# A change to a kernel

A Trainium2 kernel in Tile. Each change is traced through the code before it is run; then its result is given, and at the end why.

## The inputs

From the reference program:

~~~python
D_MODEL = 1024
BATCH = 1
SEQ = 1024
DEPTH = 1
CHUNK = 64
Q_BLOCK = 128
MAX_STREAM_OFFSET = 65536
LRU_WIDTH = D_MODEL
LRU_BLOCKS = 8
CONV_WIDTH = 4
LRU_C = 8.0
ATTN_HEADS = 8
ATTN_HEAD_DIM = D_MODEL // (2 * ATTN_HEADS)
ATTN_V_DIM = 2 * ATTN_HEAD_DIM
ATTN_QK_WIDTH = ATTN_HEADS * 2 * ATTN_HEAD_DIM
ATTN_WIDTH = ATTN_HEADS * ATTN_V_DIM
ROPE_THETA = 500000.0
ROT_DIMS = ATTN_HEAD_DIM // 4
MEM_TOKENS = 256
MEM_HEADS = 4
MEM_HEAD_DIM = 128
MEM_WIDTH = MEM_HEADS * MEM_HEAD_DIM
N_GROUPS = 4
EXPERTS_PER_GROUP = 8
N_EXPERTS = N_GROUPS * EXPERTS_PER_GROUP
TOP_K = 2
EXPERT_FF = 512
EXPERT_BLOCK = 128
IN_WIDTHS = (LRU_WIDTH, LRU_WIDTH, ATTN_QK_WIDTH, ATTN_QK_WIDTH, ATTN_WIDTH, D_MODEL, D_MODEL)
EPS = 1e-6
NEG_INF = -1e30
kernel_name = "hybrid_rglru_diffattn_hiermoe_block"
~~~

## The kernel

This version passes the check below. Parts that the changes do not touch are left out, as marked.

~~~python
import math
from contextlib import ExitStack
import numpy as np
import concourse.bass as bass
import concourse.tile as tile
from concourse import mybir
from concourse._compat import with_exitstack
from concourse.masks import make_identity
F32 = mybir.dt.float32
F32R = mybir.dt.float32r
BF = mybir.dt.bfloat16
I32 = mybir.dt.int32
AF = mybir.ActivationFunctionType
OP = mybir.AluOpType
AX = mybir.AxisListType
PSUM = bass.MemoryType.PSUM
T = 1024
D = 1024
P = 128
NB = T // P
NH = 8
NE = 32
MT = 256
CAP = 96
EPS = 1e-6
NEG = -1e30
INV_FREQ = [math.exp(float(np.float32(-math.log(500000.0)) * np.float32(i) / np.float32(8))) for i in range(8)]
LAMBDA_INIT = 0.2
C_NMIX, C_NMEM = 0, 8
C_CW = 16
C_CB, C_BA, C_BX, C_LAM = 48, 56, 64, 72
C_QN, C_KN, C_SUB, C_CQ, C_CK, C_BR = 80, 81, 82, 83, 84, 85
NVEC = 86
R_GC, R_GS, R_L = 0, 64, 128
NROW = 384
class Weights:
    def __init__(self, nc, tc, pool, pieces):
        self.nc, self.tc, self.pool, self.pieces = nc, tc, pool, pieces
        self.raw, self.hl, self.h_ins, self.dma = {}, {}, [], []
        self.flying = 0
        self.loaded = self.split = self.used = 0
        self.load_ahead, self.split_ahead = 2, 2
        self.anchor, self.want, self.last, self.floor = None, False, None, None
    def after(self, ins, to, sync=False):
        self.tc.add_manual_dep(
            ins.ins, to.ins.name,
            mybir.DependencyInfo(mybir.DependencyClass.Sync if sync else mybir.DependencyClass.NoSync,
                                 mybir.DependencyReason.DATA),
            reason="bound the run-ahead of the weight stream")
    def load(self):
        while self.loaded < min(len(self.pieces), self.split + self.load_ahead):
            i = self.loaded
            t = self.pool.tile([P, 1024], F32, tag="s", name=f"wraw{i}")
# ... lines 54 to 64 left out
    def split_one(self):
        nc, i = self.nc, self.split
        if i >= self.loaded:
            self.load_ahead = max(self.load_ahead, 1)
            self.load()
        raw = self.raw.pop(i)
        h = self.pool.tile([P, 1024], F32R, tag="s", name=f"wh{i}")
        l = self.pool.tile([P, 1024], F32R, tag="s", name=f"wl{i}")
        ins = nc.scalar.activation(h, raw, AF.Copy)
        if self.anchor is not None:
            self.after(ins, self.anchor)
        self.h_ins.append(ins)
        nc.vector.tensor_sub(l, raw, h.bitcast(F32))
        self.hl[i] = (h, l)
        self.split += 1
        self.load()
    def prefetch(self, n):
        self.floor, self.load_ahead = self.last, n
        self.load()
    def seen(self, ins):
        self.last = ins
        if self.want:
            self.anchor, self.want = ins, False
    def tick(self, n=100):
        self.load()
        for _ in range(n):
            if self.split < min(len(self.pieces), self.used + self.split_ahead):
                self.split_one()
    def take(self, n=1):
        while self.split < self.used + n:
            self.split_one()
        r = [self.hl.pop(self.used + j) for j in range(n)]
        self.used += n
        self.want = True
        return r
@with_exitstack
def block_kernel(ctx, tc, a):
    nc = tc.nc
    NS = 51
    cp = ctx.enter_context(tc.tile_pool(name="cp", bufs=1))
    S = ctx.enter_context(tc.tile_pool(name="S", bufs=NS))
    sm = ctx.enter_context(tc.tile_pool(name="sm", bufs=4))
    GB = 0
    pb1 = ctx.enter_context(tc.tile_pool(name="pb1", bufs=4 - GB, space=PSUM))
    if GB:
        pbg = ctx.enter_context(tc.tile_pool(name="pbg", bufs=GB, space=PSUM))
    pb2 = ctx.enter_context(tc.tile_pool(name="pb2", bufs=2, space=PSUM))
    dp = ctx.enter_context(tc.tile_pool(name="dp", bufs=1, space=bass.MemoryType.DRAM))
    V, A, G, E = nc.vector, nc.scalar, nc.gpsimd, nc.tensor
    def slot(name, dt=F32, shape=(P, 1024)):
        return S.tile(list(shape), dt, tag="s", name=name)
    def bank(name, dt=F32, shape=(P, 512)):
        return pb1.tile(list(shape), dt, tag="b1", name=name)
    def bank2(name, dt=F32, shape=(P, 1024)):
        return pb2.tile(list(shape), dt, tag="b2", name=name)
    def f(x):
        return x.bitcast(F32)
    def mm3(out, lh, ll, rh, rl, start, stop):
        W.seen(E.matmul(out, lh, rh, start=start, stop=False))
        E.matmul(out, lh, rl, start=False, stop=False)
        E.matmul(out, ll, rh, start=False, stop=stop)
# ... lines 126 to 130 left out
    for kind, i in order:
        src = wqk if kind == "qk" else wv
        pieces += [src[i, 0], src[i, 1]]
    pieces += [wcm[24 + j] for j in range(8)] + [wcm[16 + j] for j in range(8)]
    EARLY = [1, 4]
    for c in EARLY:
        pieces += [wcm[c], wcm[8 + c]]
    LSEQ = ("I00 I01 I02 G00 X00 G01 I10 I11 X01 G10 X02 I20 X03 I12 G11 G20 X10 I21 I22 X11 X12 G21 "
            "X13 I30 X20 I31 I32 X21 G30 X22 G31 X23 I40 X30 I41 X31 I42 G40 X32 mr G41 X33 I50 X40 "
            "I51 X41 I52 G50 X42 G51 X43 I60 X50 I61 X51 I62 G60 X52 mk G61 X53 I70 X60 I71 X61 s2 "
            "I72 G70 X62 G71 mv o X70 X71 X63 X72 mt X73 ").split()
    for op in LSEQ:
        if op[0] == "I" and op[2] == "0" and int(op[1]) not in EARLY:
# ... lines 144 to 159 left out
    W = Weights(nc, tc, S, pieces)
    x_t = []
    for tb in range(NB):
# ... lines 163 to 166 left out
            W.load()
    vec = cp.tile([P, NVEC], F32, name="vec")
    nc.gpsimd.dma_start(vec, a["vec"])
    rowt = slot("row")
    row = rowt[:, 0:NROW]
    nc.gpsimd.dma_start(row, a["row"].to_broadcast([P, NROW]))
    posi = cp.tile([P, NB], I32, name="posi")
    nc.gpsimd.dma_start(posi, a["pos"])
    ident = cp.tile([P, P], F32, name="ident")
    make_identity(nc, ident)
    negh = cp.tile([P, 16], F32, name="negh")
    G.memset(negh, -0.5)
    ebase = cp.tile([P, 8], F32, name="ebase")
    G.memset(ebase, math.e)
    ones1 = cp.tile([P, 1], F32, name="ones1")
    G.memset(ones1, 1.0)
    def rstd_of(ss, n, cnt, name):
        t = sm.tile([P, 16], F32, tag="rs0", name=name + "m")
        r = sm.tile([P, 16], F32, tag="rs1", name=name + "r")
        G.tensor_scalar(t[:, :n], ss, 1.0 / cnt, EPS, op0=OP.mult, op1=OP.add)
        G.tensor_tensor(r[:, :n], t[:, :n], negh[:, :n], op=OP.pow)
        return r
    def sumsq(src, name, junk=None):
        junk = slot(name + "j", BF) if junk is None else junk
        ss = sm.tile([P, 16], F32, tag="ss", name=name + "s")
        A.activation(junk, src, AF.Square, accum_out=ss[:, 0:1])
        return ss
    def norm_rows(src, dst, name):
        ss = sumsq(src, name)
        r = rstd_of(ss[:, 0:1], 1, D, name)
        V.tensor_scalar(dst, src, r[:, 0:1], None, op0=OP.mult)
    def transposed(srcs, gain, dst_h, dst_l, name, nk=8):
        n = len(srcs) * P
        for k in range(nk):
            ps = bank(f"{name}p{k}")
            for j, s in enumerate(srcs):
                E.transpose(ps[:, j * P:(j + 1) * P], s[:, k * P:(k + 1) * P], ident)
            h, l = dst_h(k), dst_l(k)
            A.activation(h, ps[:, :n], AF.Copy, scale=gain[:, k:k + 1])
            V.scalar_tensor_tensor(l, ps[:, :n], gain[:, k:k + 1], f(h), op0=OP.mult, op1=OP.subtract)
    for tb in range(4):
        norm_rows(x_t[tb], x_t[tb], f"n1_{tb}")
    hH = [slot(f"hH{k}", F32R) for k in range(8)]
    hL = [slot(f"hL{k}", F32R) for k in range(8)]
    gmix = vec[:, C_NMIX:C_NMIX + 8]
    W.tick(2)
    transposed(x_t[0:4], gmix, lambda k: hH[k][:, 0:512], lambda k: hL[k][:, 0:512], "t1a")
    for tb in range(4, 8):
        norm_rows(x_t[tb], x_t[tb], f"n1_{tb}")
    def second_half():
        transposed(x_t[4:8], gmix, lambda k: hH[k][:, 512:], lambda k: hL[k][:, 512:], "t1b")
# ... lines 218 to 221 left out
    for _ in range(5):
# ... lines 223 to 233 left out
    MAGIC = 12582912.0
    V.tensor_scalar(kk, ang, 1.0 / (2 * math.pi), MAGIC, op0=OP.mult, op1=OP.add)
    V.tensor_scalar(kk, kk, MAGIC, None, op0=OP.subtract)
# ... lines 237 to 244 left out
    V.tensor_tensor(ab, ab, ang, op=OP.max)
# ... lines 246 to 248 left out
    for src, dst, off in ((cs, ropeC, R_GC), (sn, ropeS, R_GS)):
# ... lines 250 to 258 left out
    neglam = cp.tile([P, 1], F32, name="neglam")
    V.tensor_sub(lam2[:, 4:5], lam2[:, 3:4], lam2[:, 2:3])
    V.tensor_scalar(neglam, lam2[:, 4:5], -LAMBDA_INIT, None, op0=OP.add)
    gq = cp.tile([P, 2], F32, name="gq")
# ... lines 263 to 266 left out
    gsub = cp.tile([P, 1], F32, name="gsub")
    V.tensor_scalar(gsub, vec[:, C_SUB:C_SUB + 1], 1.0 - LAMBDA_INIT, None, op0=OP.mult)
    qk_d = [dp.tile([2, P, T], F32, name=f"qk_d{h}") for h in range(NH)]
    v_d = [dp.tile([2, P, 2, 512], F32, name=f"v_d{i}") for i in range(NH // 2)]
    def split(src, h, l):
        A.activation(h, src, AF.Copy)
        V.tensor_tensor(l, src, f(h), op=OP.subtract)
    def tm_proj(w, half, name):
        ps = bank2(name, F32, (P, 4, 256))
        for j in range(4):
            c = slice((4 * half + j) * P, (4 * half + j) * P + P)
            for k in range(8):
                wh, wl = (x[:, (k % 4) * 256:(k % 4) * 256 + 256] for x in w[k // 4])
                mm3(ps[:, j, :], hH[k][:, c], hL[k][:, c], wh, wl, k == 0, k == 7)
            if j % 2 == 1:
                W.tick()
            if j == 1:
                yield 5.2
        return ps
    def qk_steps(h):
        w = W.take(2)
        out = [slot(f"qk{h}_{i}") for i in range(2)]
        for half in range(2):
# ... lines 290 to 293 left out
            ss = sm.tile([P, 16], F32, tag="ss", name=f"ssq{h}_{half}")
# ... lines 295 to 317 left out
    def v_steps(i):
        w = W.take(2)
        for half in range(2):
            ps = yield from tm_proj(w, half, f"pv{i}_{half}")
            vt = slot(f"v{i}_{half}", F32, (P, 2, 4, 128))
            A.activation(vt, ps.rearrange("p t (m d) -> p m t d", m=2), AF.Copy)
            for m in range(2):
                nc.sync.dma_start(v_d[i][m, :, half, :], vt[:, m].rearrange("p t d -> p (t d)"))
            yield 5.2
    def run(gen):
        for _ in gen:
            pass
# ... lines 330 to 335 left out
    NL = 0
    for kind, i in order[1:len(order) - NL]:
        run(qk_steps(i) if kind == "qk" else v_steps(i))
    tg_d = dp.tile([16, P, T], F32, name="tg_d")
    def cm_unit(w, xh, xl, ps_halves):
        wh, wl = w
        for half in range(2):
            c = slice(half * 512, half * 512 + 512)
            for k in range(8):
                kc = slice(k * P, k * P + P)
                mm3(ps_halves[half], wh[:, kc], wl[:, kc], xh[k][:, c], xl[k][:, c], k == 0, k == 7)
    lin_d = dp.tile([2 * len(EARLY), P, T], F32, name="lin_d")
    FG = 4
    def proj_steps(j, fn, scale, dst):
        w = W.take(1)[0]
        t = slot(f"tg{j}")
        for half in range(2):
            ps = pbg.tile([P, 512], F32, tag="bg", name=f"pga{j}_{half}") if GB else bank(f"pga{j}_{half}")
# ... lines 354 to 364 left out
    oT_d = dp.tile([NH, P, T], F32, name="oT_d")
# ... lines 366 to 389 left out
    CUTS = {1: [256], 2: [256], 3: [384], 4: [512], 5: [512, 256], 6: [512, 256], 7: [512, 384], 8: [512, 512]}
    wtile, wT, po = {}, {}, {}
    st_p = {}
    def scores(h, qb):
        nk = qb + 1
        n = nk * P
        st = sm.tile([P, 6], F32, tag="st", name=f"st{h}_{qb}")
        mx, ls, rl = st[:, 0:2], st[:, 2:4], st[:, 4:6]
        pp, pss = [], []
        pt = slot(f"p{h}_{qb}", F32, (P, 2, 512)) if nk <= 4 else None
# ... lines 400 to 421 left out
    def combine(h, qb):
        pp, ls, rl = st_p.pop((h, qb))
        n = (qb + 1) * P
        V.reciprocal(rl, ls)
        V.tensor_scalar(rl[:, 1:2], rl[:, 1:2], neglam, None, op0=OP.mult)
        G.tensor_scalar(pp[1][:, :n], pp[1][:, :n], rl[:, 1:2], 0.0, op0=OP.mult, op1=OP.add)
        V.scalar_tensor_tensor(pp[0][:, :n], pp[0][:, :n], rl[:, 0:1], pp[1][:, :n], op0=OP.mult, op1=OP.add)
        wtile[h, qb] = pp[0]
# ... lines 430 to 452 left out
    def pv(h, g):
        if g % 2 == 0:
            po[h, g // 2] = bank(f"po{h}_{g // 2}")
        out = po[h, g // 2][:, (g % 2) * 256:(g % 2) * 256 + 256]
        vh, vl = v_hl[h]
        tiles = wT.pop((h, g))
        for kb in range(2 * g + 2):
            th, tl = tiles[kb // 2]
            mm3(out, vh[:, kb, :], vl[:, kb, :], th[:, kb % 2, :], tl[:, kb % 2, :], kb == 0, kb == 2 * g + 1)
    nrm = {}
    def norm1(h, half):
        ps = po.pop((h, half))
        t = slot(f"o{h}_{half}", F32, (P, 2, 512))
        o, sq = t[:, 0], t[:, 1]
        A.activation(o, ps, AF.Copy)
        A.activation(sq, ps, AF.Square)
        nrm[h, half] = (o, sq)
    def norm2(h, half):
        o, sq = nrm[h, half]
        pss = bank(f"pss{h}_{half}")
        for j in range(4):
            E.matmul(pss[:, j:j + 1], sq[:, j * P:(j + 1) * P], ones1, start=True, stop=True)
        ss = sm.tile([P, 16], F32, tag="ss", name=f"sso{h}_{half}")
        V.tensor_copy(ss[:, 0:4], pss[:, 0:4])
        r = rstd_of(ss[:, 0:4], 4, 128, f"ro{h}_{half}")
        nrm[h, half] = (o, r)
    def norm3(h, half):
        o, r = nrm.pop((h, half))
        pr = bank(f"pr{h}_{half}")
        for j in range(4):
            E.transpose(pr[:, j * P:(j + 1) * P], r[:, j:j + 1].to_broadcast([P, P]), ident)
        V.scalar_tensor_tensor(o, o, gsub, pr, op0=OP.mult, op1=OP.mult)
        nc.scalar.dma_start(oT_d[h][:, half * 512:half * 512 + 512], o)
    def filler():
        for kind, i in order[len(order) - NL:]:
            yield from qk_steps(i) if kind == "qk" else v_steps(i)
        for j in range(16):
            yield from proj_steps(j, AF.Tanh, 0.5, tg_d[j])
        for j in range(2 * len(EARLY)):
            yield from proj_steps(16 + j, AF.Copy, 1.0, lin_d[j])
# ... lines 493 to 495 left out
    def feed(us):
        quota[0] += us
        while quota[0] > 0 and alive[0]:
            try:
                quota[0] -= next(stream)
            except StopIteration:
                alive[0] = False
    later = []
    def after(n, fn, *args):
        later.append([n, fn, args])
    def advance():
        now = [x for x in later if x[0] <= 0]
        later[:] = [x for x in later if x[0] > 0]
        for x in later:
            x[0] -= 1
        for _, fn, args in now:
            fn(*args)
    def post_T(h, g):
        w_transpose(h, g)
        after(PL, post_pv, h, g)
    def post_pv(h, g):
        pv(h, g)
        if g == 3:
            v_hl.pop(h)
        if g % 2 == 1:
            norm1(h, g // 2)
            after(N2, norm2, h, g // 2)
            after(N2 + 1, norm3, h, g // 2)
    TL, PL, N2 = (0, 1, 1)
    FEEDS = [2.5] + [1.7] * 2 + [1.3] * 5
    FEEDS = FEEDS if isinstance(FEEDS, list) else [FEEDS] * 8
    FQ = [1.2, 1.0, 1.0, 1.0, 1.0, 1.0, 1.0, 1.0]
    FV = [3, 3, 2.5, 4.5, 0.5, 2.5, 2.5, 2.5, 1.3, 2.5, 2.5, 2.5, 3.7, 2.5, 2.5, 1.3,
# ... lines 529 to 535 left out
    HL = (1, 3, 5, 5, 6, 7)
# ... lines 537 to 556 left out
    lv = cp.tile([P, 5, 8], F32, name="lv")
# ... lines 558 to 561 left out
    V.tensor_tensor(t1, t0, lam, op=OP.min)
    V.tensor_scalar(t0, t0, 0.0, None, op0=OP.max)
    G.tensor_tensor(t2_, ebase[:, 0:8], t1, op=OP.pow)
    V.tensor_scalar(t3, t2_, 2.0, None, op0=OP.add)
    V.reciprocal(t3, t3)
    V.tensor_tensor(t3, t3, t2_, op=OP.mult)
    V.tensor_tensor(t4, t3, t3, op=OP.mult)
    V.memset(t5, 1.0 / 19.0)
    for n in range(17, 0, -2):
        V.tensor_tensor(t5, t5, t4, op=OP.mult)
        V.tensor_scalar(t5, t5, 1.0 / n, None, op0=OP.add)
    V.tensor_tensor(t5, t5, t3, op=OP.mult)
    V.scalar_tensor_tensor(t5, t5, 2.0, t0, op0=OP.mult, op1=OP.add)
# ... lines 575 to 579 left out
    def memory_rows():
        memT = [[slot(f"mT{i}{p}", F32R, (P, 4, MT)) for i in range(2)] for p in range(2)]
        mrow = []
        for i in range(2):
            t = slot(f"mem{i}")
            nc.sync.dma_start(t, a["mem"][i * P:(i + 1) * P, :])
            norm_rows(t, t, f"nm{i}")
            mrow.append(t)
        transposed(mrow, vec[:, C_NMEM:C_NMEM + 8], lambda k: memT[0][k // 4][:, k % 4, :],
                   lambda k: memT[1][k // 4][:, k % 4, :], "tm")
        return memT
    K1 = math.sqrt(2.0 / math.pi)
    zr, lru = [], {}
    def lru_proj(c, i, name):
        if c in EARLY:
            t = slot(name)
            nc.sync.dma_start(t, lin_d[2 * EARLY.index(c) + i])
            return t
        ps = bank2(name)
        cm_unit(W.take()[0], hH, hL, [ps[:, 0:512], ps[:, 512:]])
        return ps
    def lru_in(c):
        ps = lru_proj(c, 0, f"pin{c}")
        xc = slot(f"xc{c}")
        cw = lambda j: vec[:, C_CW + j * 8 + c:C_CW + j * 8 + c + 1]
        A.activation(xc, ps, AF.Identity, bias=vec[:, C_CB + c:C_CB + c + 1], scale=cw(3))
# ... lines 606 to 618 left out
    def lru_gate(c):
        ps = lru_proj(c, 1, f"pgt{c}")
        gl = slot(f"gl{c}")
        A.activation(gl, ps, AF.Square)
        G.tensor_scalar(gl, gl, 0.044715, 1.0, op0=OP.mult, op1=OP.add)
        zr.append(gl)
        W.tick()
        yield
        V.tensor_tensor(gl, gl, ps, op=OP.mult)
        A.activation(gl, gl, AF.Tanh, scale=K1)
        V.scalar_tensor_tensor(gl, gl, 1.0, ps, op0=OP.add, op1=OP.mult)
        yield
# ... lines 631 to 642 left out
        at, q = slot(f"a{c}"), slot(f"q{c}")
        A.activation(at, tr, AF.Exp, bias=lv[:, 0, c:c + 1], scale=lv[:, 0, c:c + 1])
        A.activation(tr, tr, AF.Tanh, bias=lv[:, 1, c:c + 1], scale=lv[:, 1, c:c + 1])
        A.activation(q, at, AF.Square)
        V.scalar_tensor_tensor(tr, q, 1.0, tr, op0=OP.add, op1=OP.mult)
        A.activation(tr, tr, AF.Sqrt, scale=0.25, bias=lv[:, 4, c:c + 1])
        V.scalar_tensor_tensor(ti, ti, 1.0, xc, op0=OP.add, op1=OP.mult)
        yield
        V.tensor_tensor(ti, ti, tr, op=OP.mult)
        V.tensor_tensor_scan(q, at, ti, 0.0, op0=OP.mult, op1=OP.add)
        yield
        V.scalar_tensor_tensor(zr[c], zr[c], 0.5, q, op0=OP.mult, op1=OP.mult)
        yield
    def memory_keys():
        w = W.take(4)
        ktm = slot("ktm", F32, (P, 2, 512))
        for i in range(2):
# ... lines 660 to 667 left out
            ss = sm.tile([P, 16], F32, tag="ss", name=f"ssm{i}")
# ... lines 669 to 700 left out
    OS = 2
# ... lines 702 to 718 left out
    W.split_ahead = 4
# ... lines 720 to 736 left out
    for j in range(8):
# ... lines 738 to 740 left out
        ps = bank2(f"pya{j}")
        cm_unit(w, oH, oL, [ps[:, 0:512], ps[:, 512:]])
        W.tick()
        V.scalar_tensor_tensor(t, t, 1.0, ps, op0=OP.add, op1=OP.mult)
        ma.append(t)
    del oH, oL
    zH, zL = [], []
    for c in range(8):
        zH.append(slot(f"zH{c}", F32R))
        zL.append(slot(f"zL{c}", F32R))
        split(zr[c], zH[c], zL[c])
    del zr
    mH, mL = [], []
    for j in range(8):
# ... lines 755 to 757 left out
        ps = bank2(f"pyr{j}")
        cm_unit(w, zH, zL, [ps[:, 0:512], ps[:, 512:]])
        V.scalar_tensor_tensor(tr, tr, 1.0, ps, op0=OP.add, op1=OP.mult)
        V.tensor_tensor(m, m, tr, op=OP.add)
        mH.append(slot(f"mH{j}", F32R))
        mL.append(slot(f"mL{j}", F32R))
        A.activation(mH[j], m, AF.Copy, scale=0.5)
        V.scalar_tensor_tensor(mL[j], m, 0.5, f(mH[j]), op0=OP.mult, op1=OP.subtract)
        W.tick()
        ma[j] = None
    del zH, zL, m
    HN = 2
    h3_d = dp.tile([T, D], F32, name="h3_d")
    gffn, gncx = slot("gffn"), slot("gncx")
    nc.sync.dma_start(gncx, a["ncx"].to_broadcast([P, D]))
    nc.sync.dma_start(gffn, a["nffn"].to_broadcast([P, D]))
    gcq = cp.tile([P, 1], F32, name="gcq")
    V.tensor_scalar(gcq, vec[:, C_CQ:C_CQ + 1], 128.0 ** -0.5, None, op0=OP.mult)
    wr = slot("wr", F32, (P, 8, 36))
    wrs = slot("wrs", F32R, (P, 8, 72))
    nc.sync.dma_start(wr, a["w_r"])
    A.activation(wrs[:, :, 0:36], wr, AF.Copy)
    V.tensor_tensor(wrs[:, :, 36:72], wr, f(wrs[:, :, 0:36]), op=OP.subtract)
    def row_norm(src, gain, name):
        t = slot(f"t{name}")
        ss = sumsq(src, name, t)
        r = rstd_of(ss[:, 0:1], 1, D, name)
        V.scalar_tensor_tensor(t, src, r[:, 0:1], gain, op0=OP.mult, op1=OP.mult)
        return t
    def pair_T(src, kp, name):
        ps = bank(name, F32, (P, 2, 256))
        for kk_ in range(2):
            k = 2 * kp + kk_
            for j in range(2):
                E.transpose(ps[:, kk_, j * P:(j + 1) * P], src[j][:, k * P:(k + 1) * P], ident)
        t = slot(name + "s", F32R, (P, 2, 2, 256))
        split(ps, t[:, 0], t[:, 1])
        return t
    hc, cq, cqT, cqr, pe_, om, h3 = {}, {}, {}, {}, {}, {}, {}
    def st_A(g):
        xn = [row_norm(x1[tb], gncx, f"n2_{tb}") for tb in (2 * g, 2 * g + 1)]
        hc[g] = [pair_T(xn, kp, f"phc{g}_{kp}") for kp in range(4)]
    def st_P(tb):
        ps = bank(f"pcq{tb}")
        c = slice((tb % 2) * P, (tb % 2) * P + P)
        for k in range(8):
# ... lines 804 to 810 left out
        ss = sm.tile([P, 16], F32, tag="ss", name=f"ssc{tb}")
        V.tensor_reduce(ss[:, 0:4], qt[:, 1].rearrange("p (h d) -> p h d", h=4), axis=AX.X, op=OP.add)
        cqr[tb] = rstd_of(ss[:, 0:4], 4, 128, f"rc{tb}")
        cq[tb] = qt
        if tb % 2 == 1:
            del hc[tb // 2]
    def st_T(tb):
        qt = cq.pop(tb)
        pt = bank(f"pcqT{tb}")
        for hh in range(4):
            E.transpose(pt[:, hh * P:(hh + 1) * P], qt[:, 0, hh * P:(hh + 1) * P], ident)
        qT = slot(f"cqT{tb}", F32R, (P, 2, 512))
        A.activation(qT[:, 0], pt, AF.Copy, scale=gcq)
        V.scalar_tensor_tensor(qT[:, 1], pt, gcq, f(qT[:, 0]), op0=OP.mult, op1=OP.subtract)
        cqT[tb] = qT
    def st_S(tb):
# ... lines 827 to 831 left out
        mx = sm.tile([P, 8], F32, tag="mmx", name=f"mmx{tb}")
        V.tensor_reduce(mx[:, 0:4], pS, axis=AX.X, op=OP.max, negate=True)
        V.tensor_tensor(mx[:, 4:8], mx[:, 0:4], r[:, 0:4], op=OP.mult)
        ls = sm.tile([P, 8], F32, tag="mls", name=f"mls{tb}")
# ... lines 836 to 843 left out
    def st_O(g, heads):
        for hh in heads:
            ps = bank(f"ppT{g}_{hh}", F32, (P, 2, 256))
            for kb in range(2):
                for j in range(2):
                    E.transpose(ps[:, kb, j * P:(j + 1) * P], pe_[2 * g + j][:, hh, kb * P:(kb + 1) * P], ident)
            t = slot(f"pT{g}_{hh}", F32R, (P, 2, 2, 256))
            split(ps, t[:, 0], t[:, 1])
            pmT[g, hh] = t
        pe_done[g] = pe_done.get(g, 0) + len(heads)
        if pe_done[g] == 4:
            del pe_[2 * g], pe_[2 * g + 1]
    def st_M(g, hp):
        ps = bank(f"pmo{g}_{hp}", F32, (P, 2, 256))
        for i in range(2):
            hh = 2 * hp + i
            t = pmT.pop((g, hh))
            vc = slice(hh * P, hh * P + P)
            for kb in range(2):
                mm3(ps[:, i, :], mvH[:, kb, vc], mvL[:, kb, vc], t[:, 0, kb, :], t[:, 1, kb, :], kb == 0, kb == 1)
        t = slot(f"om{g}_{hp}", F32R, (P, 2, 2, 256))
        split(ps, t[:, 0], t[:, 1])
        om.setdefault(g, {})[hp] = t
    def st_C(tb):
        if tb >= NB - HN:
            ps = [bank(f"pco{tb}_{hf}") for hf in range(2)]
        else:
            both = bank2(f"pco{tb}")
# ... lines 872 to 881 left out
    def st_N(tb, ps):
        x, t = x1[tb], slot(f"n3_{tb}")
        ss = sm.tile([P, 16], F32, tag="ss", name=f"n3_{tb}s")
        n = len(ps)
        parts = [slice(i * D // n, (i + 1) * D // n) for i in range(n)]
        for i, c in enumerate(parts):
            V.tensor_tensor(x[:, c], x[:, c], ps[i], op=OP.add)
            A.activation(t[:, c], x[:, c], AF.Square, accum_out=ss[:, i:i + 1])
        nc.scalar.dma_start(a["out"][tb * P:(tb + 1) * P, :], x)
        if n == 2:
            m, r = (sm.tile([P, 16], F32, tag=f"rs{i}", name=f"n3_{tb}r{i}") for i in range(2))
            G.tensor_scalar(ss[:, 0:1], ss[:, 0:1], 1.0, D * EPS, op0=OP.mult, op1=OP.add)
            G.tensor_scalar(m[:, 0:1], ss[:, 1:2], ss[:, 0:1], 1.0 / D, op0=OP.add, op1=OP.mult)
            G.tensor_tensor(r[:, 0:1], m[:, 0:1], negh[:, 0:1], op=OP.pow)
        else:
            r = rstd_of(ss[:, 0:1], 1, D, f"n3_{tb}")
        for c in parts:
            V.scalar_tensor_tensor(t[:, c], x[:, c], r[:, 0:1], gffn[:, c], op0=OP.mult, op1=OP.mult)
        h3[tb] = t
        nc.scalar.dma_start(h3_d[tb * P:(tb + 1) * P, :], t)
        x1[tb] = None
    h3T, lgT = {}, {}
    def st_R(tb):
        src = h3.pop(tb)
        c = slice((tb % 2) * P, (tb % 2) * P + P)
        for kq in range(2):
            ps = bank(f"ph3T{tb}_{kq}", F32, (P, 4, P))
            for kk_ in range(4):
                k = 4 * kq + kk_
                E.transpose(ps[:, kk_, :], src[:, k * P:(k + 1) * P], ident)
            if tb % 2 == 0:
                h3T[tb // 2, kq] = [slot(f"h3T{tb}_{kq}_{i}", F32R, (P, 4, 256)) for i in range(2)]
            t = h3T[tb // 2, kq]
            split(ps, t[0][:, :, c], t[1][:, :, c])
    def st_L(g):
        pl = bank(f"plog{g}", F32, (P, 256))[0:72]
        for k in range(8):
            t = h3T[g, k // 4]
            for i in range(2):
                W.last = E.matmul(pl, wrs[:, k, :], t[i][:, k % 4, :], start=k + i == 0, stop=k + i == 8)
            if k % 4 == 3:
                del h3T[g, k // 4]
        lgT[g] = slot(f"lgT{g}", F32, (P, 256))[0:72]
        A.activation(lgT[g], pl, AF.Identity, bias=vec[0:72, C_BR:C_BR + 1])
    def st_l(g):
        src = lgT.pop(g)
        pt = bank(f"plgT{g}", F32, (P, 2, 36))
        for j in range(2):
            W.last = E.matmul(pt[:, j, :], src[:, j * P:(j + 1) * P], id2, start=True, stop=True)
        V.tensor_copy(lg[:, 2 * g:2 * g + 2, :], pt)
    rpool = {}
    def rt(name, *shape, dt=F32):
        n = math.prod(shape)
        if dt not in rpool or rpool[dt][1] + n > 1024:
            rpool[dt] = [slot(name, dt), 0]
        t, o = rpool[dt]
        rpool[dt][1] = o + n
        v = t[:, o:o + n]
        if len(shape) > 1:
            names = "abcd"[:len(shape)]
            v = v.rearrange(f"p ({' '.join(names)}) -> p {' '.join(names)}", **dict(zip(names, shape)))
        return v
    im99 = rt("im99", 8)
    G.iota(im99, pattern=[[1, 8]], base=-99, channel_multiplier=0, allow_small_or_imprecise_dtypes=True)
    slots = rt("slots", CAP)
    G.iota(slots, pattern=[[1, CAP]], base=0, channel_multiplier=0, allow_small_or_imprecise_dtypes=True)
    dcode = rt("dcode", 2, NB)
    G.iota(dcode, pattern=[[0, 2], [P, NB]], base=-2 * T, channel_multiplier=1, allow_small_or_imprecise_dtypes=True)
    jp = slot("jp")[:, 0:P]
    G.iota(jp, pattern=[[1, 128]], base=0, channel_multiplier=-1, allow_small_or_imprecise_dtypes=True)
    tri = cp.tile([P, 128], BF, name="tri")
    V.tensor_scalar(tri, jp, 0.0, None, op0=OP.is_gt)
    del jp
    onesb = cp.tile([P, 128], BF, name="onesb")
    V.memset(onesb, 1.0)
    ohf = rt("ohf", 2, NB, 32)
    mb = cp.tile([P, NB, 32], BF, name="mb")
    lgf = rt("lg", NB * 36)
    lg = lgf.rearrange("p (a b) -> p a b", a=NB)
    rk, ew, ewl = rt("rk", 2, NB), rt("ew", 2, NB), rt("ewl", 2, NB)
    ewh = sm.tile([P, 2, NB], F32R, name="ewh", bufs=1)
    id2 = rt("id2", 36)[0:72]
    V.tensor_tensor(id2, ident[0:72, 0:36], ident[0:72, 36:72], op=OP.add)
    coded = []
    def st_route(b0, n2):
        bs = slice(b0, b0 + n2)
        tmp = slot(f"route{b0}")
        off = [0]
        def tt(*shape):
            n = math.prod(shape)
            v = tmp[:, off[0]:off[0] + n]
            off[0] += n
            names = "abcd"[:len(shape)]
            return v.rearrange(f"p ({' '.join(names)}) -> p {' '.join(names)}", **dict(zip(names, shape)))
        def b3(ap, n):
            return ap[:, :, None].to_broadcast([P, n2, n])
        def first_hot(v, mxv, n):
            e, mn = tt(n2, n), tt(n2)
            iv = im99[:, None, 0:n].to_broadcast([P, n2, n])
            V.tensor_tensor(e, v, b3(mxv, n), op=OP.is_equal)
            V.tensor_tensor(e, e, iv, op=OP.mult)
            V.tensor_reduce(mn, e, axis=AX.X, op=OP.min)
            V.tensor_tensor(e, iv, b3(mn, n), op=OP.is_equal)
            return e
        gm, gd, sg, gval = tt(n2), tt(n2, 4), tt(n2), tt(n2)
        gl_ = lg[:, bs, 0:4]
        V.tensor_reduce(gm, gl_, axis=AX.X, op=OP.max)
        V.tensor_tensor(gd, gl_, b3(gm, 4), op=OP.subtract)
        A.activation(gd, gd, AF.Exp)
        ohg = first_hot(gl_, gm, 4)
        sel, el = tt(n2, 4, 8), tt(n2, 8)
        V.tensor_tensor(sel, lg[:, bs, 4:36].rearrange("p t (g e) -> p t g e", g=4),
                        ohg[:, :, :, None].to_broadcast([P, n2, 4, 8]), op=OP.mult)
        V.tensor_reduce(el, sel.rearrange("p t g e -> p t e g"), axis=AX.X, op=OP.add)
        m1, m2, dn = tt(n2), tt(n2), tt(n2)
        V.tensor_reduce(m1, el, axis=AX.X, op=OP.max)
        oh1 = first_hot(el, m1, 8)
        V.scalar_tensor_tensor(el, oh1, NEG, el, op0=OP.mult, op1=OP.add)
        V.tensor_reduce(m2, el, axis=AX.X, op=OP.max)
        oh2 = first_hot(el, m2, 8)
        for k, o in enumerate((oh1, oh2)):
            V.tensor_tensor(ohf[:, k, bs].rearrange("p t (g e) -> p t g e", g=4),
                            ohg[:, :, :, None].to_broadcast([P, n2, 4, 8]),
                            o[:, :, None, :].to_broadcast([P, n2, 4, 8]), op=OP.mult)
        V.tensor_tensor(mb[:, bs], ohf[:, 0, bs], ohf[:, 1, bs], op=OP.add)
        yield
        prk = bank(f"prk{b0}", F32, (P, n2, 32))
        for t in range(b0):
            E.matmul(prk, onesb, mb[:, t:t + 1, :].to_broadcast([P, n2, 32]), start=t == 0, stop=False)
        E.matmul(prk, tri, mb[:, bs], start=b0 == 0, stop=False)
        for t in range(n2 - 1):
            E.matmul(prk[:, t + 1:, :], onesb, mb[:, b0 + t:b0 + t + 1, :].to_broadcast([P, n2 - 1 - t, 32]),
                     start=False, stop=t == n2 - 2)
        V.tensor_reduce(sg, gd, axis=AX.X, op=OP.add)
        V.reciprocal(gval, sg)
        V.tensor_tensor(m2, m2, m1, op=OP.subtract)
        A.activation(m2, m2, AF.Exp)
        V.tensor_scalar(dn, m2, 1.0, None, op0=OP.add)
        V.reciprocal(dn, dn)
        V.tensor_tensor(ew[:, 0, bs], dn, gval, op=OP.mult)
        V.tensor_tensor(ew[:, 1, bs], ew[:, 0, bs], m2, op=OP.mult)
        V.tensor_copy(ewh[:, :, bs], ew[:, :, bs])
        V.tensor_tensor(ewl[:, :, bs], ew[:, :, bs], f(ewh[:, :, bs]), op=OP.subtract)
        va = rt(f"vals{b0}", 2, n2, 3, 32, dt=F32R)
        oh = rt(f"ohs{b0}", 2, n2, CAP, dt=F32R)
        def value(i, c):
            V.tensor_tensor(va[:, :, :, i, :], ohf[:, :, bs], c[:, :, bs, None].to_broadcast([P, 2, n2, 32]),
                            op=OP.mult)
        value(0, dcode)
        rtmp = tt(2, n2, 32)
        for k in range(2):
            V.tensor_tensor(rtmp[:, k], ohf[:, k, bs], prk, op=OP.mult)
        V.tensor_reduce(rk[:, :, bs], rtmp, axis=AX.X, op=OP.add)
        for k in range(2):
            V.tensor_tensor(oh[:, k], slots[:, None, :].to_broadcast([P, n2, CAP]),
                            rk[:, k, bs, None].to_broadcast([P, n2, CAP]), op=OP.is_equal)
        value(1, f(ewh))
        value(2, ewl)
        coded.append([(oh[:, k, t, :], va[:, k, t]) for k in range(2) for t in range(n2)])
        yield
    AS = [3,7]
    x1 = []
    for tb in range(NB):
        t = slot(f"x1_{tb}")
        nc.sync.dma_start(t, a["x"][tb * P:(tb + 1) * P, :])
        x1.append(t)
    for hf in range(2):
        w = W.take(4)
        for tb in range(NB):
            ps = bank(f"pwo{hf}_{tb}")
            c = slice(tb * P, tb * P + P)
            for k in range(8):
                kc = slice((k % 2) * 512, (k % 2) * 512 + 512)
                mm3(ps, mH[k][:, c], mL[k][:, c], w[k // 2][0][:, kc], w[k // 2][1][:, kc], k == 0, k == 7)
            oc = slice(hf * 512, hf * 512 + 512)
            V.tensor_tensor(x1[tb][:, oc], x1[tb][:, oc], ps, op=OP.add)
            W.tick()
            if hf == 1 and tb in AS:
                st_A(AS.index(tb))
    del mH, mL, w
    wcq, wco = W.take(4), None
    NG_ = NB // 2
    PF = 12,20,28,36,41
    SEQ = ("P0 T0 P1 T1 S0 S1 P2 P3 O00 O01 O02 T2 O03 T3 M00 M01 C0 A2 S2 S3 N0 C1 N1 P4 O10 O11 P5 "
           "O12 O13 T5 M10 M11 T4 A3 S5 R0 C2 R1 L0 S4 l0 r0 C3 N2 N3 P6 O20 O21 P7 T6 O22 O23 M21 f0 "
           "f1 T7 S6 M20 q0 R2 S7 R3 O30 L1 C4 O32 N4 l1 r1 R4 O33 O31 C5 N5 f2 M31 M30 f3 C6 N6 R5 "
           "L2 C7 N7 R6 f4 l2 R7 q1 L3 l3 r2 q2 ")
    done = set()
    routes = [st_route(0, 2), st_route(2, 2), st_route(4, 4)]
    pco = {}
    for op in SEQ.split():
        kind, n = op[0], int(op[1])
        if kind == "P":
            st_P(n)
            if n == NB - 1:
                wcq = None
        elif kind == "T":
            st_T(n)
        elif kind == "S":
            st_S(n)
        elif kind == "A":
            st_A(n)
        elif kind == "O":
            st_O(n, (int(op[2]),))
        elif kind == "M":
            st_M(n, int(op[2]))
        elif kind == "C":
            if wco is None:
                wco = W.take(4)
                W.split_ahead = 0
            pco[n] = st_C(n)
            if n % 2 == 1 and n - 1 in done or n % 2 == 0 and n + 1 in done:
                del om[n // 2]
            done.add(n)
        elif kind == "N":
            st_N(n, pco.pop(n))
        elif kind == "R":
            st_R(n)
        elif kind == "L":
            st_L(n)
        elif kind == "l":
            st_l(n)
        elif kind == "w":
            for _ in range(n):
                W.split_one()
        elif kind == "f":
            W.prefetch(PF[n])
        else:
            last = W.last
            next(routes[n])
    del wco, gffn, gncx, mkH, mkL, mvH, mvL, om, pco
    def b3(ap, n):
        return ap[:, :, None].to_broadcast([P, NB, n])
    pTi, pTw = bank("pTi", F32, (P, 32))[0:CAP], bank("pTw", F32, (P, 2, 32))[0:CAP]
    todo = [(x, w) for g in coded[:-1] for w in (0, 1) for x in g] + [(x, w) for w in (0, 1) for x in coded[-1]]
    for n, ((o, v), w) in enumerate(todo):
        W.last = E.matmul(pTw if w else pTi, o, v[:, 1:3, :] if w else v[:, 0, :], start=n in (0, len(coded[0])),
                          stop=n in (len(todo) - 1, len(todo) - 1 - len(coded[-1])))
        if n == 0:
            W.after(W.last, last)
    del coded
    def table(code, parts, w_, ix):
        V.tensor_scalar(ix, code, 2.0 * T, None, op0=OP.add)
        V.tensor_copy(w_, parts[:, 0])
        V.tensor_tensor(w_, w_, parts[:, 1], op=OP.add)
    wts = cp.tile([P, 32], F32, name="wts")[0:CAP]
    idx = cp.tile([P, 32], I32, name="idx")[0:CAP]
    table(pTi, pTw, wts, idx)
    xe = slot("xe")[0:CAP]
    G.memset(xe, 0.0)
    def gather(xe, tok):
        G.indirect_dma_start(out=xe, out_offset=None, in_=h3_d[:, :],
                             in_offset=bass.IndirectOffsetOnAxis(ap=tok, axis=0),
                             bounds_check=T - 1, oob_is_err=False)
    def ex_prep(n, xe):
        xh, xl = slot(f"xeh{n}", F32R, (P, 8, P))[:, :, 0:CAP], slot(f"xel{n}", F32R, (P, 8, P))[:, :, 0:CAP]
        for hf in range(2):
            ps = bank(f"pxe{n}_{hf}", F32, (P, 4, P))[:, :, 0:CAP]
            for k in range(4):
                kk_ = hf * 4 + k
                W.after(E.transpose(ps[:, k, :], xe[:, kk_ * P:(kk_ + 1) * P], ident[0:CAP, 0:CAP]), W.last)
            with tc.high_priority(offset=300):
                split(ps, xh[:, hf * 4:hf * 4 + 4, :], xl[:, hf * 4:hf * 4 + 4, :])
        return xh, xl
    def ex_gu(n, x, take, mid):
        pgu = bank2(f"pgu{n}")[0:CAP]
        for k in range(8):
            wh, wl = take()
# ... lines 1150 to 1152 left out
            mid(k)
        th = slot(f"th{n}", F32, (P, 512))[0:CAP]
        with tc.high_priority(offset=300):
            A.activation(th, pgu[:, 0:512], AF.Silu)
            V.tensor_tensor(th, th, pgu[:, 512:], op=OP.mult)
        return th
    def ex_at(n, th):
        pa = bank(f"pa{n}", F32, (P, 4, P))[:, :, 0:CAP]
        for k in range(4):
            E.transpose(pa[:, k, :], th[:, k * P:(k + 1) * P], ident[0:CAP, 0:CAP])
        ah = slot(f"ah{n}", F32R, (P, 2, 4, P))[:, :, :, 0:CAP]
        with tc.high_priority(offset=300):
            split(pa, ah[:, 0], ah[:, 1])
        return ah
    def ex_down(n, ah, take, wcol, dest, mid=lambda k: None):
        py = [bank(f"py{n}_{hf}")[0:CAP] for hf in range(2)]
        for k in range(4):
            mid(k)
# ... lines 1171 to 1178 left out
        G.indirect_dma_start(out=a["out"][:, :], out_offset=bass.IndirectOffsetOnAxis(ap=dest, axis=0),
                             in_=y, in_offset=None, bounds_check=T - 1, oob_is_err=False, compute_op=OP.add)
    def take_static():
        r = W.take()[0]
        W.tick()
        return r
    W.flying = 4
    W.split_ahead, W.load_ahead = 3,37
    gather(xe, idx[:, 0:1])
    nblk, xend, xst, one32 = (lgf[:, i * 32:(i + 1) * 32] for i in range(4))
    nmi = cp.tile([P, 1], I32, name="nmi")
# ... lines 1190 to 1195 left out
        V.tensor_scalar(nblk, pcn, float(CAP), None, op0=OP.is_gt)
# ... lines 1197 to 1199 left out
        V.tensor_tensor_scan(xend, one32, nblk, 0.0, op0=OP.mult, op1=OP.add)
        V.tensor_tensor(xst, xend, nblk, op=OP.subtract)
        V.tensor_copy(nmi, xend[:, 31:32])
    for _ in range(4):
# ... lines 1204 to 1207 left out
    LK = 2
    def last_at(k):
        if k == LK:
            ahs.append(ex_at(str(NE - 1), ths.pop(0)))
    for e in range(NE + 1):
        def mid(k):
            if k == 2 and e > 0:
                ahs.append(ex_at(str(e - 1), ths.pop(0)))
            if k == 4 and e + 1 < NE:
                xs_.append(ex_prep(str(e + 1), xe))
                if e + 2 < NE:
                    gather(xe, idx[:, e + 2:e + 3])
# ... lines 1220 to 1229 left out
    ebi = cp.tile([P, 1], I32, name="ebi")
    V.memset(bno, 0.0)
    n_more = nc.values_load(nmi[0:1, 0:1], min_val=0, max_val=2 * T // CAP)
    with tc.For_i(0, n_more, 1):
        ohe, tmp = rt("ohe", 32), rt("otmp", 32)
        V.tensor_scalar(tmp, xst, bno, None, op0=OP.is_le)
        V.scalar_tensor_tensor(ohe, xend, bno, tmp, op0=OP.is_gt, op1=OP.mult)
        V.tensor_tensor(tmp, ohe, xst, op=OP.mult)
# ... lines 1238 to 1243 left out
        V.tensor_scalar(bno, bno, 1.0, None, op0=OP.add)
# ... lines 1245 to 1247 left out
        V.tensor_reduce(mt, pr_, axis=AX.X, op=OP.add)
# ... lines 1249 to 1255 left out
        pt = bank("pTabx", F32, (P, 4))[0:CAP]
# ... lines 1257 to 1262 left out
        idxx = cp.tile([P, 1], I32, name="idxx")[0:CAP]
# ... lines 1264 to 1269 left out
        def take_dyn():
            nm, k = srcs.pop(0)
            raw, h, l = ring[len(srcs) % 3]
            nc.sync.dma_start(raw, a[nm][bass.ds(er, 1), k * P:(k + 1) * P, :].rearrange("o p d -> (o p) d"))
            split(raw, h, l)
            return h, l
        th = ex_gu("x", ex_prep("x", xe), take_dyn, lambda k: None)
        ex_down("x", ex_at("x", th), take_dyn, wx, idxx)
def _layout(i):
# ... lines 1279 to 1281 left out
    def cm(m):
        n = m.shape[1] // 128
        return np.ascontiguousarray(m.reshape(8, 128, n, 128).transpose(2, 1, 0, 3)).reshape(n, 128, 1024)
    def tm(m, c):
        kk, n, r = m.shape[0] // 128, m.shape[1] // c, 1024 // c
        x = m.reshape(kk // r, r, 128, n, c).transpose(3, 0, 2, 1, 4)
        return np.ascontiguousarray(x).reshape(n, kk // r, 128, 1024)
    def col(v):
        return v.reshape(-1, 128).T
    lru_in, gate, q, k, v, g_lru, g_attn = np.split(w, 7, axis=1)
    qk = np.stack([q.reshape(1024, 8, 128), k.reshape(1024, 8, 128)], axis=2).reshape(1024, 2048)
    vec = np.concatenate([
        col(g["norm_mix"][0]), col(g["norm_mem"][0]), col(g["conv_w"][0].reshape(-1)),
        col(g["conv_b"][0]), col(g["lru_ba"][0]), col(g["lru_bx"][0]), col(g["lru_lambda"][0]),
        np.tile(g["q_norm"][0], 2)[:, None], np.tile(g["k_norm"][0], 2)[:, None],
# ... lines 1297 to 1314 left out
def kernel(**inputs):
# ... lines 1316 to 1319 left out
    for name, v in _layout(inputs).items():
        arrays[f"in_{name}"] = v
        aps[name] = nc.dram_tensor(f"in_{name}", v.shape, mybir.dt.from_np(v.dtype), kind="ExternalInput").ap()
    aps["out"] = nc.dram_tensor("out", (T, D), F32, kind="ExternalOutput").ap()
# ... lines 1324 to 1328 left out
~~~

## The check

Each version is built for the chip and then run in the instruction-level simulator with its race detector on. The run must end, and the outputs must be finite and agree with the reference within bounds. A version can fail by a data race, a semaphore race, a deadlock, NaN or inf, wrong values, a read of memory that it has not written, or a refusal by the build. The simulator fills memory that was never written with NaN and refuses most reads of bytes that still belong to an earlier tile. Tile gives a tile its slot at its first write; tiles of one tag take their slots in the order in which the code first writes them, while other ready work may be reordered; a deadlock over slots is found when the kernel is built.

## Change 1, to the kernel above

~~~diff
--- before.py
+++ after.py
@@ -170,6 +170,9 @@
     rowt = slot("row")
     row = rowt[:, 0:NROW]
     nc.gpsimd.dma_start(row, a["row"].to_broadcast([P, NROW]))
+    gcol = cp.tile([P, 8], F32, name="gcol")
+    with nc.allow_non_contiguous_dma(reason="1024 gains, one per channel"):
+        nc.gpsimd.dma_start(gcol, a["nffn"].rearrange("o (k p) -> p (o k)", p=P))
     posi = cp.tile([P, NB], I32, name="posi")
     nc.gpsimd.dma_start(posi, a["pos"])
     ident = cp.tile([P, P], F32, name="ident")
@@ -776,6 +779,7 @@
     wr = slot("wr", F32, (P, 8, 36))
     wrs = slot("wrs", F32R, (P, 8, 72))
     nc.sync.dma_start(wr, a["w_r"])
+    V.tensor_tensor(wr, wr, gcol[:, :, None].to_broadcast([P, 8, 36]), op=OP.mult)
     A.activation(wrs[:, :, 0:36], wr, AF.Copy)
     V.tensor_tensor(wrs[:, :, 36:72], wr, f(wrs[:, :, 0:36]), op=OP.subtract)
     def row_norm(src, gain, name):
@@ -889,46 +893,46 @@
             A.activation(t[:, c], x[:, c], AF.Square, accum_out=ss[:, i:i + 1])
         nc.scalar.dma_start(a["out"][tb * P:(tb + 1) * P, :], x)
         if n == 2:
-            m, r = (sm.tile([P, 16], F32, tag=f"rs{i}", name=f"n3_{tb}r{i}") for i in range(2))
+            m = sm.tile([P, 16], F32, tag="rs0", name=f"n3_{tb}r0")
+            r = sm.tile([P, 16], F32, tag="rs1", name=f"n3_{tb}r1")
             G.tensor_scalar(ss[:, 0:1], ss[:, 0:1], 1.0, D * EPS, op0=OP.mult, op1=OP.add)
             G.tensor_scalar(m[:, 0:1], ss[:, 1:2], ss[:, 0:1], 1.0 / D, op0=OP.add, op1=OP.mult)
-            G.tensor_tensor(r[:, 0:1], m[:, 0:1], negh[:, 0:1], op=OP.pow)
+            G.tensor_tensor(r3[:, tb:tb + 1], m[:, 0:1], negh[:, 0:1], op=OP.pow)
         else:
             r = rstd_of(ss[:, 0:1], 1, D, f"n3_{tb}")
-        for c in parts:
-            V.scalar_tensor_tensor(t[:, c], x[:, c], r[:, 0:1], gffn[:, c], op0=OP.mult, op1=OP.mult)
+            V.tensor_copy(r3[:, tb:tb + 1], r[:, 0:1])
         h3[tb] = t
+    def st_H(tb):
+        t = h3.pop(tb)
+        V.scalar_tensor_tensor(t, x1[tb], r3[:, tb:tb + 1], gffn, op0=OP.mult, op1=OP.mult)
         nc.scalar.dma_start(h3_d[tb * P:(tb + 1) * P, :], t)
-        x1[tb] = None
-    h3T, lgT = {}, {}
+        used(tb)
+    xT, uses = {}, [0] * NB
+    def used(tb):
+        uses[tb] += 1
+        if uses[tb] == 2:
+            x1[tb] = None
     def st_R(tb):
-        src = h3.pop(tb)
-        c = slice((tb % 2) * P, (tb % 2) * P + P)
+        src = x1[tb]
         for kq in range(2):
-            ps = bank(f"ph3T{tb}_{kq}", F32, (P, 4, P))
+            ps = bank(f"pxT{tb}_{kq}", F32, (P, 4, P))
             for kk_ in range(4):
                 k = 4 * kq + kk_
                 E.transpose(ps[:, kk_, :], src[:, k * P:(k + 1) * P], ident)
-            if tb % 2 == 0:
-                h3T[tb // 2, kq] = [slot(f"h3T{tb}_{kq}_{i}", F32R, (P, 4, 256)) for i in range(2)]
-            t = h3T[tb // 2, kq]
-            split(ps, t[0][:, :, c], t[1][:, :, c])
-    def st_L(g):
-        pl = bank(f"plog{g}", F32, (P, 256))[0:72]
+            t = xT[tb, kq] = slot(f"xT{tb}_{kq}", F32R, (P, 2, 4, P))
+            split(ps, t[:, 0], t[:, 1])
+        del src
+        used(tb)
+    def st_L(tb):
+        pl = bank(f"plog{tb}", F32, (P, 2, 36))
         for k in range(8):
-            t = h3T[g, k // 4]
+            t = xT[tb, k // 4]
             for i in range(2):
-                W.last = E.matmul(pl, wrs[:, k, :], t[i][:, k % 4, :], start=k + i == 0, stop=k + i == 8)
+                W.last = E.matmul(pl, t[:, i, k % 4, :], wrs[:, k, :], start=k + i == 0, stop=k + i == 8)
             if k % 4 == 3:
-                del h3T[g, k // 4]
-        lgT[g] = slot(f"lgT{g}", F32, (P, 256))[0:72]
-        A.activation(lgT[g], pl, AF.Identity, bias=vec[0:72, C_BR:C_BR + 1])
-    def st_l(g):
-        src = lgT.pop(g)
-        pt = bank(f"plgT{g}", F32, (P, 2, 36))
-        for j in range(2):
-            W.last = E.matmul(pt[:, j, :], src[:, j * P:(j + 1) * P], id2, start=True, stop=True)
-        V.tensor_copy(lg[:, 2 * g:2 * g + 2, :], pt)
+                del xT[tb, k // 4]
+        V.scalar_tensor_tensor(lg[:, tb, :], pl[:, 0, :], r3[:, tb:tb + 1], brow, op0=OP.mult, op1=OP.add)
+        V.scalar_tensor_tensor(lg[:, tb, :], pl[:, 1, :], r3[:, tb:tb + 1], lg[:, tb, :], op0=OP.mult, op1=OP.add)
     rpool = {}
     def rt(name, *shape, dt=F32):
         n = math.prod(shape)
@@ -956,12 +960,14 @@
     V.memset(onesb, 1.0)
     ohf = rt("ohf", 2, NB, 32)
     mb = cp.tile([P, NB, 32], BF, name="mb")
-    lgf = rt("lg", NB * 36)
+    lgf, brow, r3 = rt("lg", NB * 36), rt("brow", 36), rt("r3", NB)
+    pbr = bank("pbr")
+    E.transpose(pbr[:, 0:P], vec[:, C_BR:C_BR + 1].to_broadcast([P, P]), ident)
+    V.tensor_copy(brow, pbr[:, 0:36])
+    del pbr
     lg = lgf.rearrange("p (a b) -> p a b", a=NB)
     rk, ew, ewl = rt("rk", 2, NB), rt("ew", 2, NB), rt("ewl", 2, NB)
     ewh = sm.tile([P, 2, NB], F32R, name="ewh", bufs=1)
-    id2 = rt("id2", 36)[0:72]
-    V.tensor_tensor(id2, ident[0:72, 0:36], ident[0:72, 36:72], op=OP.add)
     coded = []
     def st_route(b0, n2):
         bs = slice(b0, b0 + n2)
@@ -1012,16 +1018,6 @@
         for t in range(n2 - 1):
             E.matmul(prk[:, t + 1:, :], onesb, mb[:, b0 + t:b0 + t + 1, :].to_broadcast([P, n2 - 1 - t, 32]),
                      start=False, stop=t == n2 - 2)
-        V.tensor_reduce(sg, gd, axis=AX.X, op=OP.add)
-        V.reciprocal(gval, sg)
-        V.tensor_tensor(m2, m2, m1, op=OP.subtract)
-        A.activation(m2, m2, AF.Exp)
-        V.tensor_scalar(dn, m2, 1.0, None, op0=OP.add)
-        V.reciprocal(dn, dn)
-        V.tensor_tensor(ew[:, 0, bs], dn, gval, op=OP.mult)
-        V.tensor_tensor(ew[:, 1, bs], ew[:, 0, bs], m2, op=OP.mult)
-        V.tensor_copy(ewh[:, :, bs], ew[:, :, bs])
-        V.tensor_tensor(ewl[:, :, bs], ew[:, :, bs], f(ewh[:, :, bs]), op=OP.subtract)
         va = rt(f"vals{b0}", 2, n2, 3, 32, dt=F32R)
         oh = rt(f"ohs{b0}", 2, n2, CAP, dt=F32R)
         def value(i, c):
@@ -1035,6 +1031,16 @@
         for k in range(2):
             V.tensor_tensor(oh[:, k], slots[:, None, :].to_broadcast([P, n2, CAP]),
                             rk[:, k, bs, None].to_broadcast([P, n2, CAP]), op=OP.is_equal)
+        V.tensor_reduce(sg, gd, axis=AX.X, op=OP.add)
+        V.reciprocal(gval, sg)
+        V.tensor_tensor(m2, m2, m1, op=OP.subtract)
+        A.activation(m2, m2, AF.Exp)
+        V.tensor_scalar(dn, m2, 1.0, None, op0=OP.add)
+        V.reciprocal(dn, dn)
+        V.tensor_tensor(ew[:, 0, bs], dn, gval, op=OP.mult)
+        V.tensor_tensor(ew[:, 1, bs], ew[:, 0, bs], m2, op=OP.mult)
+        V.tensor_copy(ewh[:, :, bs], ew[:, :, bs])
+        V.tensor_tensor(ewl[:, :, bs], ew[:, :, bs], f(ewh[:, :, bs]), op=OP.subtract)
         value(1, f(ewh))
         value(2, ewl)
         coded.append([(oh[:, k, t, :], va[:, k, t]) for k in range(2) for t in range(n2)])
@@ -1061,13 +1067,19 @@
     del mH, mL, w
     wcq, wco = W.take(4), None
     NG_ = NB // 2
+    idx = cp.tile([P, 32], I32, name="idx")[0:CAP]
+    V.memset(idx[:, 0:1], 2 * T)
+    nil = slot("nil", F32, (P, NVEC))[0:CAP]
+    G.memset(nil, 0.0)
+    G.indirect_dma_start(out=nil, out_offset=None, in_=a["vec"][:, :],
+                         in_offset=bass.IndirectOffsetOnAxis(ap=idx[:, 0:1], axis=0), bounds_check=P - 1, oob_is_err=False)
     PF = 12,20,28,36,41
-    SEQ = ("P0 T0 P1 T1 S0 S1 P2 P3 O00 O01 O02 T2 O03 T3 M00 M01 C0 A2 S2 S3 N0 C1 N1 P4 O10 O11 P5 "
-           "O12 O13 T5 M10 M11 T4 A3 S5 R0 C2 R1 L0 S4 l0 r0 C3 N2 N3 P6 O20 O21 P7 T6 O22 O23 M21 f0 "
-           "f1 T7 S6 M20 q0 R2 S7 R3 O30 L1 C4 O32 N4 l1 r1 R4 O33 O31 C5 N5 f2 M31 M30 f3 C6 N6 R5 "
-           "L2 C7 N7 R6 f4 l2 R7 q1 L3 l3 r2 q2 ")
+    SEQ = ("P0 T0 P1 T1 S0 S1 P2 P3 O00 O01 O02 T2 O03 T3 M00 M01 C0 A2 S2 S3 N0 C1 H0 N1 H1 P4 O10 O11 P5 "
+           "O12 O13 T5 M10 M11 T4 A3 S5 R0 C2 R1 L0 S4 L1 r0 C3 N2 H2 N3 H3 P6 O20 O21 P7 T6 O22 O23 M21 f0 "
+           "f1 T7 S6 M20 q0 R2 S7 R3 O30 L2 C4 O32 N4 H4 L3 r1 R4 O33 O31 C5 N5 H5 f2 M31 M30 f3 C6 L4 N6 R5 q1 "
+           "R6 L5 r2 C7 N7 q2 L6 R7 L7 r3 H6 H7 f4 q3 ")
     done = set()
-    routes = [st_route(0, 2), st_route(2, 2), st_route(4, 4)]
+    routes = [st_route(2 * i, 2) for i in range(4)]
     pco = {}
     for op in SEQ.split():
         kind, n = op[0], int(op[1])
@@ -1099,8 +1111,8 @@
             st_R(n)
         elif kind == "L":
             st_L(n)
-        elif kind == "l":
-            st_l(n)
+        elif kind == "H":
+            st_H(n)
         elif kind == "w":
             for _ in range(n):
                 W.split_one()
@@ -1121,12 +1133,12 @@
             W.after(W.last, last)
     del coded
     def table(code, parts, w_, ix):
-        V.tensor_scalar(ix, code, 2.0 * T, None, op0=OP.add)
+        ins = V.tensor_scalar(ix, code, 2.0 * T, None, op0=OP.add)
         V.tensor_copy(w_, parts[:, 0])
         V.tensor_tensor(w_, w_, parts[:, 1], op=OP.add)
+        return ins
     wts = cp.tile([P, 32], F32, name="wts")[0:CAP]
-    idx = cp.tile([P, 32], I32, name="idx")[0:CAP]
-    table(pTi, pTw, wts, idx)
+    W.anchor, W.want = table(pTi, pTw, wts, idx), False
     xe = slot("xe")[0:CAP]
     G.memset(xe, 0.0)
     def gather(xe, tok):
~~~

### Trace

1. The diff, in order.
 - `gcol` (pool cp, [128,8]) is loaded from `nffn`; `wr` is multiplied by it in place.
 - `st_N`: the pow now writes `r3[:, tb:tb+1]`, or a V copy does. The gain multiply and the `h3_d` store move to new `st_H`, and `used` counts two users of `x1[tb]`.
 - `st_R` transposes `x1` and allocates new S tiles `xT{tb}_{kq}`, two for every tb (before: four `h3T` tiles per pair, at the even tb).
 - `st_L` runs per tb, token-major, into bank `plog{tb}`; `st_l`, `lgT` and `id2` go.
 - `brow` and `r3` come from `rt`; `pbr` is one bank.
 - `st_route`: the weight arithmetic moves below the one-hot; four routes of 2 blocks replace 2+2+4.
 - `idx` moves up; `nil` (tag "s") takes a dummy indirect gather.
 - `SEQ` is reordered; `PF` stays 12,20,28,36,41.
 - `table` returns an instruction used as the weight anchor.

2. Algebra of the logits. Contraction is over channels: lhsT `t[:, i, k%4, :]` is [128 ch,128 tok], rhs `wrs[:, k, :]` is [128,72], and the output holds 72 fp32, inside one bank. Start falls at k=i=0 and stop at k+i=8 (k=7, i=1). Both halves are scaled by r3 and added with `brow` once. Gain p+128k meets `wr` row k on partition p through `"o (k p) -> p (o k)"`. `brow` takes column C_BR rows 0..35, whereas the old sum also took rows 36..71; `_layout` is left out there, so whether those rows are zero stays unseen.

3. Engine legality. Each `scalar_tensor_tensor` on `pl` has one PSUM tensor; the other is SBUF, and r3 is a pointer scalar. The pow on GpSimd reads and writes SBUF only. The PSUM page of the Trainium skill limits a VectorE instruction to one PSUM tensor input, and these keep to it.

4. Who writes r3 before `st_L`? N0 and N1 precede L0, L1; N4 precedes L4; N7 precedes L7. R follows N for each tb (N5 before R5, N6 before R6, N7 before R7). Routes: r0 after L1, r1 after L3, r2 after L5, r3 after L7; each q follows its r. `mb` blocks 0..b0-1 are written by then. In the moved block, `value(1)` and `value(2)` still come after the writes of `ewh` and `ewl`.

5. The dummy gather. Index 2048 against `bounds_check=P - 1` is 127, with `oob_is_err=False`, so no row is fetched; `nil` is memset and never used afterwards. `table` overwrites `idx` later through the same tile, a tracked order.

6. `rt` capacity. F32: 8+96+16+512+288+36+8+16+16+16 = 1012 of 1024, one slot. F32R: each route takes 384+384 = 768, so one slot per route, four in all; the old split also needed four.

7. Slots of tag "s": NS = 51. The weight loads take them in `load`: `while self.loaded < min(len(self.pieces), self.split + self.load_ahead)`. Some of `load` is left out, but this loop line is printed. After `wco = W.take(4)` with `W.split_ahead = 0`, nothing splits in the loop, so f2 brings 28 raw tiles and f3 brings 36. Question: can the 8 loads of f3 all get slots before later tiles of the tag are needed?

8. First the old order, for calibration: `M31 M30 f3 C6 N6 R5 L2 C7`. Tiles that persist at f3, besides h3[5] and the four `h3T` tiles given at R4: 36 raw, 8 of wco (4 pairs), 2 of om[3], x1[6], x1[7], wrs, the F32 `rt` slot, gffn, the F32R slot of route 0, tmp of route 1. That is 36+8+2+2+1+1+1+1+1 = 53. It exceeds 51, yet it resolves: C7 needs no new S slot. R5 splits into `h3T` tiles already given at R4, so its banks free themselves. L2's bank may be held waiting for `lgT`, but three other banks of tag b1 remain. C7 runs and lets go of 8+2 tiles. At f4 the old count is 41 + h3[7] + 4 h3T + lgT + tmp + wrs + two `rt` slots = 51, which agrees with the constant 41.

9. Now the new order after f3: `C6 L4 N6 R5 q1 R6 L5 r2 C7`. Tiles of tag "s" first written after the f3 loads, in code order: `n3_6`, `xT5_0`, `xT5_1`, the F32R slot of route 1, `xT6_0`, `xT6_1`, `route4`, `n3_7`. None may take its slot before the 8 loads.

10. What is held while the loads wait?
 - wco 8: the last use is C7.
 - om[3] 2: C7 reads it too.
 - x1[6]: N6 and H6 need `n3_6`. x1[7]: C7, N7.
 - wrs (L5..L7), gffn (H6), the F32 `rt` slot, route 0's F32R slot (read by the pTi matmuls).
 - route 1's tmp: r1 is done, but q1 still reads gd, m1, m2 and needs its new F32R slot.
 Released without any new slot: xT4 (2, after L4), x1[5] (H5 done, R5's transposes write only PSUM), h3[5].
 Held besides raw tiles: 8+2+2+1+1+1+1+1 = 17. With 28 raw from f2 that is 45, leaving 6 slots for 8 loads.

11. Can C7 break this, as before? C7 has tb = 7 >= NB - HN = 6, so it takes two banks of tag b1, four in all. In code order b1 goes: pco6_0, pco6_1, plog4, pxT5_0, pxT5_1, prk2, pxT6_0, pxT6_1, plog5, pco7_0, pco7_1. pco6 is released by the V add of N6, needing no slot, and plog4 by writes into `lg`. pxT5_0 and pxT5_1 are released only by `split(ps, t[:, 0], t[:, 1])` into xT5, which stands behind the loads. prk2's reader `V.tensor_tensor(rtmp[:, k], ohf[:, k, bs], prk, ...)` writes old tmp and may run, so prk2 is freed. Then pxT5_0, pxT5_1, pxT6_0 and pxT6_1 fill all four banks, every one waiting for an S slot. plog5 and pco7 have no bank.

12. The circle: two loads of f3 wait for a slot; the nearest releases are wco and om[3] at C7; C7 waits for b1 banks; the banks wait for splits into xT5 and xT6; those wait in slot order behind the two loads. Raw tiles cannot go either, as their splits are coded in the expert phase. Reordering other ready work opens no bank.

13. Remaining places: at f4 the new order has 41 raw, route 3's tmp, the F32 slot and three F32R slots, one more at q3: 47, within 51. The anchor from `table` on V precedes later splits, so it adds no backward edge. In `st_N`, `r` of the n == 2 branch is never written or read.

14. Weighing: the slot and bank circle follows from counts in printed lines, short by two, and would be met while the kernel is built, before any value is computed. The open points are the unseen remainder of `load` and the bias rows 36..71 of `_layout`. Forecast: a deadlock over slots between f3 and C7.

Verdict before the run: it deadlocks (chance of passing: 27 in 100).

### Result

The version deadlocked.

~~~text
DeadlockException: Deadlock detected!
Tile wraw131_12063 (needed by I-12064, InstDMACopy from kernel.py::54) is waiting for a slot of tag 's' of pool 'S' (bufs=51); all of that tag's slots are held by gffn_10023, im99_10035, om3_0_12046, om3_1_12030, vals0_11742, wh92_10670, wh93_10676, wh94_10937, wh95_10943, wl92_10671, wl93_10677, wl94_10938, wl95_10944, wraw100_11659, wraw101_11661, wraw102_11663, wraw103_11665, wraw104_11667, wraw105_11669, wraw106_11671, wraw107_11673, wraw108_11675, wraw109_11677, wraw110_11679, wraw111_11681, wraw112_11683, wraw113_11685, wraw114_11687, wraw115_11689, wraw116_12001, wraw117_12003, wraw118_ [cut]
If the tiles on a line above must be live at the same time, raise bufs= for their tag or give some of them another tag.
  line 1336, in kernel: with tile.TileContext(nc, schedule_with_timeline_sim=True) as tc:
~~~

## Trying a fix

Steps 10 to 12 found it. With wco at 92 to 95, `wraw131` ends f3's 36; `wh92`..`wl95`, `om3_0` and `om3_1` are the ten tiles only C7 frees. Only one load lacks a slot; the list is cut. C7 must precede the bank-holding splits.

~~~diff
--- before.py
+++ after.py
@@ -1077,6 +1077,6 @@
     SEQ = ("P0 T0 P1 T1 S0 S1 P2 P3 O00 O01 O02 T2 O03 T3 M00 M01 C0 A2 S2 S3 N0 C1 H0 N1 H1 P4 O10 O11 P5 "
            "O12 O13 T5 M10 M11 T4 A3 S5 R0 C2 R1 L0 S4 L1 r0 C3 N2 H2 N3 H3 P6 O20 O21 P7 T6 O22 O23 M21 f0 "
-           "f1 T7 S6 M20 q0 R2 S7 R3 O30 L2 C4 O32 N4 H4 L3 r1 R4 O33 O31 C5 N5 H5 f2 M31 M30 f3 C6 L4 N6 R5 q1 "
-           "R6 L5 r2 C7 N7 q2 L6 R7 L7 r3 H6 H7 f4 q3 ")
+           "f1 T7 S6 M20 q0 R2 S7 R3 O30 L2 C4 O32 N4 H4 L3 r1 R4 O33 O31 C5 N5 H5 f2 M31 M30 f3 C6 C7 L4 N6 R5 q1 "
+           "R6 L5 r2 N7 q2 L6 R7 L7 r3 H6 H7 f4 q3 ")
     done = set()
     routes = [st_route(2 * i, 2) for i in range(4)]
~~~

C6 and C7 now ask for four banks before any bank whose split waits behind `wraw131`, and need no slot of tag "s". C7 then frees ten slots. The later peak counts to about 49 of 51. N7's adds need no slot, so the `pco7` banks clear. Left over are faults the build hid: the bias rows of `_layout`, left-out lines, and values never yet compared. Chance of passing: 77 in 100.

The patched version passed the check.

The run confirms that C7 after C6 breaks the circle with PF still at 36; the patched version was not run on a chip. The patch cures the fault and keeps the rest of the change. "C7 must precede the bank-holding splits" is too strong: few enough f3 loads would also leave slots for those splits. That C6 and C7 read `wco` and `om[3]` and need no slot of tag "s" rests on lines 872 to 881 of `st_C`, which are left out; the pass agrees with it. Given up is the order L4, N6, R5 before C7; in code order N7, which reads the `pco7` banks, now stands further behind C7.

## Why change 1 failed

Tile gives slots of one tag in code order, so a load without a slot holds back every later first write of the tag; banks filled for those writes stay taken. The bank half is traced from code; the message names only the slots. In the first kernel only N6, R5 and L2 stood between C6 and C7: N6 takes no bank, R5 split into `h3T` tiles already given at R4, and L2 could hold only one bank behind a slot.

On a chip. The build stops while the instructions are being ordered, so no program exists and nothing reaches a chip.

The trace in hindsight. The trace's forecast was right, decided by steps 11 and 12. Step 10 is false in "route 1's tmp: r1 is done, but q1 still reads gd, m1, m2 and needs its new F32R slot": the instructions of q1 that use tmp touch, besides tmp, only ohf, prk, rk and ew, which need no new slot of this tag. No route2 is in the sorted list, so tmp was free. Held besides raw is 16, not 17; 28+16 = 44 leaves 7 slots, not 6. Hence "two loads of f3 wait for a slot" in step 12 and "short by two" in step 14 should say one. The patched version's pass settles the doubts, for the check, on the left-out `load` lines and bias rows 36 to 71.

To carry over. When a change puts new tile allocations ahead of the op that frees a prefetch's slots, recount the held slots at that prefetch and check whether the freeing op can still get its PSUM banks, since banks may wait for splits queued behind the prefetch's loads.
